# A change to a kernel

A Trainium2 kernel in raw Bass for eight cores. Each change is traced through the code before it is run; then its result is given, and at the end why.

## The inputs

From the reference program:

~~~python
D_MODEL = 2048
BATCH = 2
SEQ = 4096
DEPTH = 1
N_MEM = 256
ATT_HEAD_DIM = 128
ATT_WIDTH = D_MODEL // 2
ATT_HEADS = ATT_WIDTH // ATT_HEAD_DIM
MOBA_BLOCK = 256
MOBA_TOPK = 3
Q_CHUNK = 64
SGU_WIDTH = D_MODEL // 2
SGU_CHUNK = 128
SGU_GROUP_DIM = 128
SGU_GROUPS = SGU_WIDTH // SGU_GROUP_DIM
MEM_HEADS = 4
MEM_WIDTH = D_MODEL // 2
MEM_HEAD_DIM = MEM_WIDTH // MEM_HEADS
N_BRANCH = 3
DN_ALPHA = (2 * DEPTH) ** 0.25
DN_BETA = (8 * DEPTH) ** -0.25
LN_EPS = 1e-5
IN_WIDTHS = (ATT_WIDTH, ATT_WIDTH, ATT_WIDTH, ATT_WIDTH,
             SGU_WIDTH, SGU_WIDTH, SGU_WIDTH,
             MEM_WIDTH, MEM_WIDTH,
             N_BRANCH * D_MODEL)
def setup_inputs(seed: int = 0) -> dict:
    key = jax.random.key(seed)
    ks = jax.random.split(key, 32)
    def nrm(k, shape, fan_in, scale=1.0):
        return jax.random.normal(k, shape, jnp.float32) * (scale * fan_in ** -0.5)
    in_scales = (1.0, 1.0, DN_BETA, 1.0, DN_BETA, DN_BETA, 1.0, 1.0, 1.0, 1.0)
    w_in = jnp.concatenate([nrm(ks[10 + i], (D_MODEL, w), D_MODEL, sc)
                            for i, (w, sc) in enumerate(zip(IN_WIDTHS, in_scales))], axis=1)
    return {
        'x': jax.random.normal(ks[0], (BATCH, SEQ, D_MODEL), jnp.float32),
        'mem': jax.random.normal(ks[1], (BATCH, N_MEM, D_MODEL), jnp.float32),
        'w_in': w_in,
        'w_mem_k': nrm(ks[2], (D_MODEL, MEM_WIDTH), D_MODEL),
        'w_mem_v': nrm(ks[3], (D_MODEL, MEM_WIDTH), D_MODEL, DN_BETA),
        'w_s': nrm(ks[4], (SGU_GROUPS, SGU_CHUNK, SGU_CHUNK), SGU_CHUNK),
        'b_s': 1.0 + 0.1 * jax.random.normal(ks[5], (SGU_GROUPS, SGU_CHUNK), jnp.float32),
        'ln_v_g': 1.0 + 0.02 * jax.random.normal(ks[6], (SGU_WIDTH,), jnp.float32),
        'ln_v_b': 0.02 * jax.random.normal(ks[7], (SGU_WIDTH,), jnp.float32),
        'w_branch_attn': nrm(ks[8], (ATT_WIDTH, D_MODEL), ATT_WIDTH, DN_BETA),
        'w_branch_sgu': nrm(ks[9], (SGU_WIDTH, D_MODEL), SGU_WIDTH, DN_BETA),
        'w_branch_mem': nrm(ks[20], (MEM_WIDTH, D_MODEL), MEM_WIDTH, DN_BETA),
        'w_out': nrm(ks[21], (D_MODEL, D_MODEL), D_MODEL, DN_BETA),
        'ln_g': 1.0 + 0.02 * jax.random.normal(ks[22], (D_MODEL,), jnp.float32),
        'ln_b': 0.02 * jax.random.normal(ks[23], (D_MODEL,), jnp.float32),
    }
~~~

## The kernel

This version passes the check below. Parts that the changes do not touch are left out, as marked.

~~~python
import concourse.bass as bass
import concourse.mybir as mybir
import numpy as np
from contextlib import ExitStack
from concourse.bass_utils import run_bass_kernel_spmd
F32 = mybir.dt.float32
BF16 = mybir.dt.bfloat16
AF = mybir.ActivationFunctionType
ALU = mybir.AluOpType
AX = mybir.AxisListType
BIGM = 1.0e4
SCALE_A = 128.0 ** -0.5
SCALE_C = 256.0 ** -0.5
DN_ALPHA = 2.0 ** 0.25
LN_EPS = 1e-5
KB = 1024
class Sem:
    def __init__(self, handle, name, counts):
        self.handle, self.name, self.n = handle, name, 0
        self.known = counts.get(name)
        self.now = {}
    def up(self, *event, by=1):
        self.n += by
        self.now[event] = self.n
        return by
    def value(self, event):
        return self.known[event] if self.known is not None else 0
class Engine:
    def __init__(self, h):
        self.h, self.past = h, {}
    def wait_ge(self, sem, *event):
        v = sem.value(event)
        if v > self.past.get(sem.name, 0):
            self.h.wait_ge(sem.handle, v)
            self.past[sem.name] = v
class Banks:
    def __init__(self, known):
        self.known, self.now, self.emptied, self.turn = known, {}, {}, {}
    def take(self, pe, ring, tile, *emptied_by):
        i = self.turn.get(ring, 0)
        self.turn[ring] = i + 1
        bank = ring[i % len(ring)]
        for sem, *event in self.emptied.get(bank, ()):
            pe.wait_ge(sem, *event)
        self.emptied[bank] = emptied_by
        self.now[tile] = bank
        return bank
    def of(self, *tile):
        return self.known[tile] if self.known else 0
# ... lines 50 to 65 left out
UNITS = attention_units()
NU = len(UNITS)
LAST = {half: max(i for i, u in enumerate(UNITS) if u[0] == half) for half in range(2)}
FIRST = {half: min(i for i, u in enumerate(UNITS) if u[0] == half) for half in range(2)}
LAG = 4
def k_pos(g, r):
    return g if r == 0 else 8 + 3 * g + r - 1
def build(counts, places):
    nc = bass.Bass("TRN2", target_bir_lowering=False)
    di = lambda name, shape: nc.dram_tensor(name, shape, F32, kind="ExternalInput").ap()
# ... lines 76 to 96 left out
    out_d = nc.dram_tensor("out", [8, 128, 2048], F32, kind="ExternalOutput").ap()
    kT_d = nc.dram_tensor("kT_scr", [8, 128, 4096], BF16).ap()
    v_d = nc.dram_tensor("v_scr", [8, 128, 32, 128], BF16).ap()
    sel_d = nc.dram_tensor("sel_scr", [8, 128, 128], BF16).ap()
    den_d = nc.dram_tensor("den_scr", [8, 2, 4, 512], F32).ap()
    rec_d = nc.dram_tensor("rec_scr", [8, 2, 512], F32).ap()
    with ExitStack() as st:
        sbt = lambda name, shape, dt: st.enter_context(nc.sbuf_tensor(name, shape, dt))
        sems = []
        def sem(name):
            s = Sem(st.enter_context(nc.semaphore(name)), name, counts)
            sems.append(s)
            return s
        banks = Banks(places)
        R_XT = sbt("R_XT", [128, 16 * KB], BF16)
        R_Y = sbt("R_Y", [128, 24 * KB], BF16)
        R_MG = sbt("R_MG", [128, 16 * KB], BF16)
        R_P = sbt("R_P", [128, 42 * KB], BF16)
# ... lines 115 to 132 left out
        PS = [st.enter_context(nc.psum_tensor("ps%d" % i, [128, 512], F32)) for i in range(8)]
        def P(kb, n, dt=BF16):
            o = int(kb * 512)
            return R_P[:, o:o + n] if dt == BF16 else R_P[:, o:o + 2 * n].bitcast(F32)
        xT = R_XT[:, :].rearrange("p (k t) -> p k t", k=16)
        Y = R_Y[:, :].rearrange("p (c t) -> p c t", c=24)
# ... lines 139 to 146 left out
        trilf = P(80, 128, F32)
        kso = [P(32 + 2 * i, 1024) for i in range(4)]
        vso = P(40, 8192).rearrange("p (h t d) -> p h t d", h=8, t=8)
        xc = [P(12 * i, 6144).rearrange("p (k t) -> p k t", k=16) for i in range(2)]
        kst = [P(32 + 6 * i, 3072).rearrange("p (h t) -> p h t", h=8) for i in range(2)]
        vst = [P(44 + 6 * i, 3072).rearrange("p (h t d) -> p h t d", h=8, t=3) for i in range(2)]
        memT = P(24, 4096).rearrange("p (k m) -> p k m", k=16)
        m_w = [1024 - 128 * g for g in range(8)]
        m_off = [2 * sum(m_w[:g]) for g in range(8)]
        mask = P(0, 9216)
        bsb = P(24, 1024, F32)
        mvt = [otmp[:, 128 * i:128 * i + 128].bitcast(BF16) for i in range(2)]
        pT = [P(32 + i, 512) for i in range(8)]
        gu, szg = P(40, 1024), P(42, 1024)
        sz = [P(44 + 2 * i, 1024) for i in range(2)]
        sm = P(48, 128, F32).rearrange("p (t n) -> p t n", t=8)
        sel = P(48.5, 128, F32).rearrange("p (t n) -> p t n", t=8)
        top8 = P(49, 64, F32).rearrange("p (t e) -> p t e", t=8)
        selb, selT = P(49.25, 128), P(49.5, 128)
        mtmp = P(50, 512, F32)
        dsb = [P(52 + 2 * i, 512, F32) for i in range(2)]
        qT = [P(56 + 2 * i, 1024) for i in range(2)]
        kt_sb = [R_MG[:, i * 4096:(i + 1) * 4096] for i in range(2)]
        vh_sb = [R_MG[:, 8192 + i * 4096:8192 + (i + 1) * 4096].rearrange("p (n d) -> p n d", n=32) for i in range(2)]
        mkT = P(76, 2048).rearrange("p (c m) -> p c m", c=8)
        mvv = P(80, 2048).rearrange("p (t c) -> p t c", t=2)
        qc = [P(kb, 2048).rearrange("p (c t) -> p c t", c=2) for kb in (40, 4)]
        szc = [P(8 + 4 * i, 2048).rearrange("p (c t) -> p c t", c=2) for i in range(2)]
        gate = [P(16 + 4 * i, 1024, F32) for i in range(3)]
        wbr_sb = [[P(44 + 6 * p + 2 * br, 1024).rearrange("p (k n) -> p k n", k=8) for br in range(3)] for p in range(2)]
        m0, m1 = rden[:], otmp[:]
        wo_at = [[P(0, 8192), P(28, 8192), P(72, 6144), R_XT[:, 0:8192]][q].rearrange("p (k n) -> p k n", n=512) for q in range(4)]
        wo_end = P(56, 2048).rearrange("p (k n) -> p k n", n=512)
        wo_kc = lambda q, kc: wo_end[:, kc - 12, :] if q == 2 and kc >= 12 else wo_at[q][:, kc, :]
        rr = [R_XT[:, 8192 + i * 4096:12288 + i * 4096].bitcast(F32) for i in range(2)]
        rr += [R_Y[:, i * 4096:(i + 1) * 4096].bitcast(F32) for i in range(4)]
        lng_b, lnb_b = R_Y[:, 16384:20480].bitcast(F32), R_Y[:, 20480:24576].bitcast(F32)
        l_ident, l_tri, l_trilf, l_wst, l_bs, l_memT = [sem("l_" + n) for n in "ident tri trilf wst bs memT".split()]
        l_past, l_addc, l_lnvg, l_lnvb, l_lng, l_lnb = [sem("l_" + n) for n in "past addc lnvg lnvb lng lnb".split()]
        l_xo = [sem("l_xo%d" % i) for i in range(9)]
        l_vg = [[sem("l_vg%d%d" % (half, i)) for i in range(9 - half)] for half in range(2)]
        l_wk = [sem("l_wk%d" % i) for i in range(8)]
        l_va = [[sem("l_va%d%d" % (i, j)) for j in range(2)] for i in range(2)]
        l_xc = [sem("l_xc%d" % i) for i in range(2)]
        l_ws = [sem("l_ws%d" % i) for i in range(4)]
        l_kt = [sem("l_kt%d" % i) for i in range(2)]
        l_vh = [sem("l_vh%d" % i) for i in range(2)]
        l_mask = [sem("l_mask%d" % g) for g in range(8)]
        l_wbr = [[sem("l_wbr%d%d" % (p, br)) for br in range(3)] for p in range(2)]
        l_wo = [[sem("l_wo%d%d" % (q, j)) for j in range(2)] for q in range(4)]
        l_den = [sem("l_den%d" % i) for i in range(2)]
        l_rec = [sem("l_rec%d" % i) for i in range(2)]
        l_rr = [sem("l_rr%d" % i) for i in range(6)]
        st_ko = [sem("st_ko%d" % i) for i in range(4)]
        st_vo = [sem("st_vo%d" % i) for i in range(2)]
        st_k = [sem("st_k%d" % i) for i in range(2)]
        st_v = [[sem("st_v%d%d" % (i, j)) for j in range(2)] for i in range(2)]
        st_sel = sem("st_sel")
        st_den = [sem("st_den%d" % i) for i in range(2)]
        st_rec = [sem("st_rec%d" % i) for i in range(2)]
        st_out = [[sem("st_out%d%d" % (i, j)) for j in range(4 if i == 1 else 2)] for i in range(6)]
        pe_kv, pe_proj, pe_att, pe_mix, pe_mem, pe_br, pe_o = [sem("pe_" + n) for n in "kv proj att mix mem br o".split()]
        act_kv, act_proj, act_exp, act_ln, act_mem, act_vg = [sem("act_" + n) for n in "kv proj exp ln mem vg".split()]
        dve_c, dve_kv, dve_sel, dve_msk, dve_fin, dve_ln, dve_mix, dve_mem, dve_mrg, dve_o, dve_vg = [
            sem("dve_" + n) for n in "c kv sel msk fin ln mix mem mrg o vg".split()]
        W = []
        for c in range(8):
            W += [("q", 0, wA[0])] * (c == 7) + [("mk", c, wmk[c]), ("mv", c, wmv[c])]
        W += [("z", 0, wA[24]), ("zg", 0, wA[48]), ("u", 0, wA[32])]
        for h in range(1, 8):
            W += [("q", h, wA[h]), ("zg", h, wA[48 + h]), ("u", h, wA[32 + h]), ("z", h, wA[24 + h])]
        for c in range(4):
            W += [("qc", 2 * c + i, wA[56 + 2 * c + i]) for i in range(2)] + [("zc", 2 * c + i, wA[64 + 2 * c + i]) for i in range(2)]
        for fc in range(16):
            W += [("g%d" % br, fc, wA[72 + br * 16 + fc]) for br in range(3)]
        slot_of, before_of, last_of = {}, {}, {}
        for i, (n, c, _) in enumerate(W):
            sl = i % 4 if i < 62 else (i - 62) % 3
            slot_of[n, c], before_of[n, c], last_of[sl] = sl, last_of.get(sl), (n, c)
        KV_ON_ACT = lambda t, half: (t + half) % 2 == 0
        PIECES = [[slice(w * j, w * j + w) for j in range(2048 // w)] for w in [1024] * 7 + [512]]
        O_ORDER = [(tt, q) for tt in range(2) for q in range(3)] + [(0, 3), (1, 3)] + [(tt, q) for tt in range(2, 8) for q in range(4)]
        ALL8, SCORES, SIDE, PAIR = tuple(range(8)), (4, 5, 6, 7), (4, 5, 6, 7, 3), (6, 7)
        def pool_program(h):
            e = Engine(h)
            def load_vg(half, i, k0, k1):
                s = l_vg[half][i]
                h.dma_start(out=wB[:, half, k0:k1, :], in_=wBvg[half][:, k0:k1, :]).then_inc(s.handle, s.up(by=16))
            for kc in range(2):
                h.dma_start(out=xT[:, kc:kc + 1, :], in_=xo[0][:, kc:kc + 1, :]).then_inc(l_xo[kc].handle, l_xo[kc].up(by=16))
                load_vg(0, kc, kc, kc + 1)
            load_vg(1, 0, 0, 2)
            for i in range(1, 8):
                h.dma_start(out=xT[:, 2 * i:2 * i + 2, :], in_=xo[i]).then_inc(l_xo[i + 1].handle, l_xo[i + 1].up(by=16))
                load_vg(0, i + 1, 2 * i, 2 * i + 2)
                load_vg(1, i, 2 * i, 2 * i + 2)
            e.wait_ge(l_vg[1][6])
            for hd in range(8):
                if hd == 2:
                    e.wait_ge(l_vg[1][7])
                h.dma_start(out=wk_sb[hd], in_=wA[8 + hd]).then_inc(l_wk[hd].handle, l_wk[hd].up(by=16))
            for half in range(2):
                e.wait_ge(pe_proj, "vg", 3, 7, half)
                for j in range(2):
                    ks = slice(8 * j, 8 * j + 8)
                    s = l_va[half][j]
                    h.dma_start(out=wB[:, half, ks, :], in_=wBva[half][:, ks, :]).then_inc(s.handle, s.up(by=16))
            h.dma_start(out=identb[:], in_=ident_d).then_inc(l_ident.handle, l_ident.up(by=16))
            h.dma_start(out=trib[:], in_=tril_d).then_inc(l_tri.handle, l_tri.up(by=16))
            source = {(n, c): src for n, c, src in W}
            def stream(*names):
                for name, c in names:
                    if before_of[name, c]:
                        e.wait_ge(pe_proj, *before_of[name, c], 1)
                    s = l_ws[slot_of[name, c]]
                    h.dma_start(out=ws[slot_of[name, c]], in_=source[name, c]).then_inc(s.handle, s.up(name, c, by=16))
            e.wait_ge(dve_ln, "vn", 7)
            for g in range(8):
                if g >= 2:
                    e.wait_ge(pe_kv, "v", g - 2, 2, 1)
                h.dma_start(out=xc[g % 2], in_=xc_d[g]).then_inc(l_xc[g % 2].handle, l_xc[g % 2].up(g, by=16))
                if g == 0:
                    h.dma_start(out=memT, in_=memTl).then_inc(l_memT.handle, l_memT.up(by=16))
                if g >= 1:
                    stream(("mk", g - 1), ("mv", g - 1))
            stream(("q", 0), ("mk", 7), ("mv", 7), ("z", 0), ("zg", 0), ("u", 0))
            for hd in range(1, 8):
                stream(("q", hd), ("zg", hd), ("u", hd), ("z", hd))
            def load_wbr(fc):
                for br in range(3):
                    if fc >= 2:
                        e.wait_ge(pe_br, fc - 2, 1, br)
                    s = l_wbr[fc % 2][br]
                    h.dma_start(out=wbr_sb[fc % 2][br], in_=wbr[br, fc]).then_inc(s.handle, s.up(fc, by=16))
            def load_wo(q):
                for j in range(2):
                    s = l_wo[q][j]
                    cut = 12 if q == 2 else 8
                    if j == 0:
                        h.dma_start(out=wo_at[q][:, 0:cut, :], in_=wo[q][:, 0:cut, :]).then_inc(s.handle, s.up(by=16))
                    elif q == 2:
                        h.dma_start(out=wo_end, in_=wo[q][:, 12:16, :]).then_inc(s.handle, s.up(by=16))
                    else:
                        h.dma_start(out=wo_at[q][:, 8:16, :], in_=wo[q][:, 8:16, :]).then_inc(s.handle, s.up(by=16))
            for c in range(4):
                stream(("qc", 2 * c), ("qc", 2 * c + 1), ("zc", 2 * c), ("zc", 2 * c + 1))
                if c == 1:
                    e.wait_ge(dve_fin, 7, 1, "y")
                    e.wait_ge(pe_att, "pv", 7, NU // 4 - 1)
                    load_wbr(0)
                    load_wbr(1)
            stream(("g0", 0), ("g1", 0), ("g2", 0))
            for fc in range(1, 16):
                stream(("g0", fc), ("g1", fc), ("g2", fc))
                if fc + 1 < 16:
                    load_wbr(fc + 1)
                if fc in (3, 6, 9):
                    e.wait_ge(pe_mem, "pv", 3, 1, 1)
                    e.wait_ge(dve_mem, 3, 1, "y1")
                    load_wo(fc // 3 - 1)
            e.wait_ge(pe_proj, "g2", 15, 1)
            load_wo(3)
        def sp_program(h):
            e = Engine(h)
            e.wait_ge(l_vg[1][7])
            h.dma_start(out=past_s[:], in_=past_d.rearrange("p (t n) -> p t n", t=8)).then_inc(l_past.handle, l_past.up(by=16))
            h.dma_start(out=addc[:], in_=addc_d.rearrange("p (t n) -> p t n", t=8)).then_inc(l_addc.handle, l_addc.up(by=16))
            h.dma_start(out=lnvg_b, in_=lnvg_d.partition_broadcast(128)).then_inc(l_lnvg.handle, l_lnvg.up(by=16))
            h.dma_start(out=lnvb_b, in_=lnvb_d.partition_broadcast(128)).then_inc(l_lnvb.handle, l_lnvb.up(by=16))
            h.dma_start(out=wst, in_=wsT_d).then_inc(l_wst.handle, l_wst.up(by=16))
            h.dma_start(out=trilf, in_=tril_d).then_inc(l_trilf.handle, l_trilf.up(by=16))
            for hd in range(8):
                e.wait_ge(act_kv, "ko", hd)
                e.wait_ge(dve_kv, "ko", hd)
                h.dma_start(out=kT_d[hd][:, 0:1024], in_=kso[hd % 4]).then_inc(st_ko[hd % 4].handle, st_ko[hd % 4].up(hd, by=16))
            for half in range(2):
                e.wait_ge(act_kv, "vo", 6 if half == 0 else 7, half)
                e.wait_ge(dve_kv, "vo", 7 if half == 0 else 6, half)
                h.dma_start(out=v_d[4 * half:4 * half + 4, :, 0:8, :].rearrange("h p n d -> p h n d"), in_=vso[:, 4 * half:4 * half + 4]).then_inc(
                    st_vo[half].handle, st_vo[half].up(by=16))
            for g in range(8):
                e.wait_ge(act_kv, "k", g, 6)
                e.wait_ge(dve_kv, "k", g, 7)
                p0 = 1024 + 384 * g
                h.dma_start(out=kT_d[:, :, p0:p0 + 384].rearrange("h d t -> d h t"), in_=kst[g % 2]).then_inc(st_k[g % 2].handle, st_k[g % 2].up(g, by=16))
                for half in range(2):
                    e.wait_ge(act_kv, "v", g, 2 if half == 0 else 1, half)
                    e.wait_ge(dve_kv, "v", g, 1 if half == 0 else 2, half)
                    n0 = 8 + 3 * g
                    s = st_v[g % 2][half]
                    h.dma_start(out=v_d[4 * half:4 * half + 4, :, n0:n0 + 3, :].rearrange("h p n d -> p h n d"), in_=vst[g % 2][:, 4 * half:4 * half + 4]).then_inc(
                        s.handle, s.up(g, by=16))
                    if g == 7 and half == 0:
                        store_sel(h, e, 0)
            def load_kt(hd):
                h.dma_start(out=kt_sb[hd % 2], in_=kT_d[hd]).then_inc(l_kt[hd % 2].handle, l_kt[hd % 2].up(hd, by=16))
            def load_vh(hd):
                h.dma_start(out=vh_sb[hd % 2], in_=v_d[hd]).then_inc(l_vh[hd % 2].handle, l_vh[hd % 2].up(hd, by=16))
            def load_mask(hd, g):
                if hd >= 1:
                    e.wait_ge(dve_msk, hd - 1, max(i for i, u in enumerate(UNITS) if any(k[0] == g for k, _, _ in u[2])))
                e.wait_ge(st_sel, hd)
                src = sel_d[hd].rearrange("(n t) q -> n (t q)", t=8)[2 * g:2 * g + 2, 128 * g:1024].partition_broadcast(128)
                dst = mask[:, m_off[g]:m_off[g] + 2 * m_w[g]].rearrange("p (a w) -> p a w", a=2)
                h.dma_start(out=dst, in_=src).then_inc(l_mask[g].handle, l_mask[g].up(hd, by=16))
            for i in range(4):
                e.wait_ge(st_ko[i], 4 + i)
            e.wait_ge(st_k[0], 6)
            e.wait_ge(st_k[1], 7)
            e.wait_ge(pe_proj, "mv", 7, 1)
            h.dma_start(out=bsb, in_=bs_d.partition_broadcast(128)).then_inc(l_bs.handle, l_bs.up(by=16))
            e.wait_ge(pe_kv, "v", 7, 2, 0)
            load_kt(0)
            for g in range(3):
                load_mask(0, g)
            e.wait_ge(pe_kv, "v", 7, 2, 1)
            for half in range(2):
                e.wait_ge(st_vo[half])
                for p in range(2):
                    e.wait_ge(st_v[p][half], 6 + p)
            load_vh(0)
            for g in range(3, 8):
                load_mask(0, g)
            def turn_sums(hd, half):
                e.wait_ge(dve_fin, hd, half, "d")
                s = st_den[half]
                h.dma_start(out=den_d[hd, half], in_=dsb[half][0:128:32, :]).then_inc(s.handle, s.up(hd, by=16))
                e.wait_ge(s, hd)
                h.dma_start(out=dq[:, half], in_=den_d[hd, half].rearrange("j (p q) -> p j q", q=16)).then_inc(l_den[half].handle, l_den[half].up(hd, by=16))
            def hand_round(hd, half):
                e.wait_ge(dve_fin, hd, half, "r")
                s = st_rec[half]
                h.dma_start(out=rec_d[hd, half:half + 1].rearrange("o (p q) -> (o p) q", q=16), in_=rq[:, half, 1]).then_inc(s.handle, s.up(hd, by=16))
                e.wait_ge(s, hd)
                h.dma_start(out=dsb[half], in_=rec_d[hd, half].partition_broadcast(128)).then_inc(
                    l_rec[half].handle, l_rec[half].up(hd, by=16))
            for hd in range(8):
                nxt = hd + 1
                turn_sums(hd, 0)
                if nxt < 8:
                    if hd >= 1:
                        e.wait_ge(pe_att, "pv", hd - 1, NU // 4 - 1)
                    load_kt(nxt)
                    load_vh(nxt)
                hand_round(hd, 0)
                turn_sums(hd, 1)
                if nxt < 8:
                    store_sel(h, e, nxt)
                    for g in range(3):
                        load_mask(nxt, g)
                hand_round(hd, 1)
                if nxt < 8:
                    for g in range(3, 8):
                        load_mask(nxt, g)
            e.wait_ge(pe_proj, "g2", 15, 1)
            for tt in range(6):
                if tt == 2:
                    for br in range(3):
                        e.wait_ge(pe_br, 15, 1, br)
                h.dma_start(out=rr[tt], in_=xown[tt]).then_inc(l_rr[tt].handle, l_rr[tt].up(tt, by=16))
                if tt == 2:
                    h.dma_start(out=lng_b, in_=lng_d.partition_broadcast(128)).then_inc(l_lng.handle, l_lng.up(by=16))
                    h.dma_start(out=lnb_b, in_=lnb_d.partition_broadcast(128)).then_inc(l_lnb.handle, l_lnb.up(by=16))
            for tt in range(8):
                sl = tt % 6
                for j, cs in enumerate(PIECES[tt]):
                    e.wait_ge(dve_o, "y", tt, j)
                    s = st_out[sl][j]
                    h.dma_start(out=out_d[tt][:, cs], in_=rr[sl][:, cs]).then_inc(s.handle, s.up(tt, by=16))
                if tt < 2:
                    for j in range(len(PIECES[tt])):
                        e.wait_ge(st_out[sl][j], tt)
                    h.dma_start(out=rr[sl], in_=xown[tt + 6]).then_inc(l_rr[sl].handle, l_rr[sl].up(tt + 6, by=16))
            for tt in range(2, 8):
                for j in range(len(PIECES[tt])):
                    e.wait_ge(st_out[tt % 6][j], tt)
        def store_sel(h, e, hd):
            e.wait_ge(dve_sel, hd, "selT")
            h.dma_start(out=sel_d[hd], in_=selT).then_inc(st_sel.handle, st_sel.up(hd, by=16))
        def pe_program(h):
            e = Engine(h)
            def vg_bank(four, tt, half):
                who = (act_vg, tt, half) if four == 0 else (dve_vg, four, tt, half)
                return banks.take(e, ALL8, ("vg", four, tt, half), who)
            for four in range(4):
                for i in (2 * four, 2 * four + 1):
                    for ks in ([(0,), (1,)] if i == 0 else [(2 * i, 2 * i + 1)]):
                        n = ks[0] if i == 0 else i + 1
                        e.wait_ge(l_xo[n])
                        e.wait_ge(l_vg[0][n])
                        for tt in range(8):
                            if ks[0] == 4 * four:
                                vg_bank(four, tt, 0)
                            for kc in ks:
                                m = h.matmul(PS[tt][:, :], lhsT=xT[:, kc, tt * 128:(tt + 1) * 128], rhs=wB[:, 0, kc, :], start=kc == 4 * four, stop=kc == 4 * four + 3)
                            if ks[-1] == 4 * four + 3:
                                m.then_inc(pe_proj.handle, pe_proj.up("vg", four, tt, 0))
                for i in (2 * four, 2 * four + 1):
                    e.wait_ge(l_vg[1][i])
                for tt in range(8):
                    vg_bank(four, tt, 1)
                    for kc in range(4 * four, 4 * four + 4):
                        m = h.matmul(PS[tt][:, :], lhsT=xT[:, kc, tt * 128:(tt + 1) * 128], rhs=wB[:, 1, kc, :], start=kc == 4 * four, stop=kc == 4 * four + 3)
                    m.then_inc(pe_proj.handle, pe_proj.up("vg", four, tt, 1))
            for hd in range(8):
                e.wait_ge(l_wk[hd])
                for half in range(2):
                    who = act_kv if half == 0 else dve_kv
                    b = banks.take(e, ALL8, ("ko", hd, half), (who, "ko", hd), (dve_kv, "kor", hd, half))
                    for kc in range(16):
                        i = h.matmul(PS[b][:, :], lhsT=wk_sb[hd][:, kc, :], rhs=xT[:, kc, half * 512:(half + 1) * 512], start=kc == 0, stop=kc == 15)
                    i.then_inc(pe_kv.handle, pe_kv.up("ko", hd, half))
            for half in range(2):
                for tt in range(8):
                    who = act_kv if KV_ON_ACT(tt, half) else dve_kv
                    b = banks.take(e, ALL8, ("vo", tt, half), (who, "vo", tt, half))
                    for kc in range(16):
                        e.wait_ge(l_va[half][kc // 8])
                        i = h.matmul(PS[b][:, :], lhsT=xT[:, kc, tt * 128:(tt + 1) * 128], rhs=wB[:, half, kc, :], start=kc == 0, stop=kc == 15)
                    i.then_inc(pe_kv.handle, pe_kv.up("vo", tt, half))
            bank_of = {}
            def proj(ring, name, c, half, ks=range(16)):
                sl = slot_of[name, c]
                if ks[0] == 0:
                    e.wait_ge(l_ws[sl], name, c)
                    if name in ("q", "qc"):
                        who = (act_kv if half == 0 else dve_kv, name, c, half)
                    else:
                        who = (act_proj, name, c, half)
                    bank_of[name] = banks.take(e, ring, (name, c, half), who)
                for kc in ks:
                    i = h.matmul(PS[bank_of[name]][:, :], lhsT=ws[sl][:, kc, :], rhs=xT[:, kc, half * 512:(half + 1) * 512], start=kc == 0, stop=kc == 15)
                if ks[-1] == 15:
                    i.then_inc(pe_proj.handle, pe_proj.up(name, c, half))
            def block_scores(ring, hd):
                e.wait_ge(act_kv, "q", hd, 0)
                e.wait_ge(dve_kv, "q", hd, 1)
                e.wait_ge(dve_kv, "kmb")
                b = banks.take(e, ring, ("sb", hd), (dve_sel, hd, "sm"))
                for tt in range(8):
                    i = h.matmul(PS[b][:, tt * 16:(tt + 1) * 16], lhsT=qT[hd % 2][:, tt * 128:(tt + 1) * 128], rhs=kmb[:, hd, :], start=True, stop=True)
                i.then_inc(pe_att.handle, pe_att.up("sb", hd))
            def transpose_sel(ring, hd):
                e.wait_ge(l_ident)
                e.wait_ge(dve_sel, hd, "selb")
                b = banks.take(e, ring, ("selT", hd), (dve_sel, hd, "selT"))
                h.transpose(out=PS[b][:, 0:64].bitcast(BF16), in_=selb, identity=identb[:]).then_inc(pe_att.handle, pe_att.up("selT", hd))
            def mix(ring, g):
                for hb in range(2):
                    e.wait_ge(dve_ln, "vn", 7)
                    e.wait_ge(dve_c, "wcb")
                    b = banks.take(e, ring, ("mix", g, hb), (dve_mix, g, hb, "b"))
                    for t4 in range(4):
                        tt = hb * 4 + t4
                        i = h.matmul(PS[b][:, t4 * 128:(t4 + 1) * 128], lhsT=Y[:, 8 + g, tt * 128:(tt + 1) * 128], rhs=wcb[:, g, :], start=True, stop=True)
                    i.then_inc(pe_mix.handle, pe_mix.up(g, hb))
            for g in range(8):
                if g == 7:
                    proj(ALL8, "q", 0, 0)
                    proj(ALL8, "q", 0, 1)
                e.wait_ge(l_xc[g % 2], g)
                for hd in range(8):
                    who = (act_kv if hd % 2 == 0 else dve_kv, "k", g, hd)
                    b = banks.take(e, ALL8, ("k", g, hd), who, (dve_kv, "kr", g, hd))
                    for kc in range(16):
                        i = h.matmul(PS[b][:, 0:384], lhsT=wk_sb[hd][:, kc, :], rhs=xc[g % 2][:, kc, :], start=kc == 0, stop=kc == 15)
                    i.then_inc(pe_kv.handle, pe_kv.up("k", g, hd))
                e.wait_ge(l_memT)
                for name in ("mk", "mv"):
                    sl = slot_of[name, g]
                    e.wait_ge(l_ws[sl], name, g)
                    b = banks.take(e, ALL8, (name, g), (act_mem, name, g))
                    for kc in range(16):
                        i = h.matmul(PS[b][:, 0:256], lhsT=ws[sl][:, kc, :], rhs=memT[:, kc, :], start=kc == 0, stop=kc == 15)
                    i.then_inc(pe_proj.handle, pe_proj.up(name, g, 1))
                for half in range(2):
                    for t in range(3):
                        who = act_kv if KV_ON_ACT(t, half) else dve_kv
                        b = banks.take(e, ALL8, ("v", g, t, half), (who, "v", g, t, half))
                        for kc in range(16):
                            i = h.matmul(PS[b][:, :], lhsT=xc[g % 2][:, kc, t * 128:(t + 1) * 128], rhs=wB[:, half, kc, :], start=kc == 0, stop=kc == 15)
                        i.then_inc(pe_kv.handle, pe_kv.up("v", g, t, half))
                        if (t, half) == (0, 0):
                            turn_mv(h, e, g)
# ... lines 531 to 541 left out
            def score(hd, ui):
                e.wait_ge(l_kt[hd % 2], hd)
                b = banks.take(e, SCORES, ("s", hd, ui), (act_exp, hd, ui))
                c = 0
                for (g, r), x0, x1 in UNITS[ui][2]:
                    k = k_pos(g, r) * 128
                    i = h.matmul(PS[b][:, c:c + x1 - x0], lhsT=kt_sb[hd % 2][:, k:k + 128], rhs=qT[hd % 2][:, x0:x1], start=True, stop=True)
                    c += x1 - x0
                i.then_inc(pe_att.handle, pe_att.up("s", hd, ui))
            def pv(hd, ui):
                half, g, parts = UNITS[ui]
                e.wait_ge(l_vh[hd % 2], hd)
                if ui == FIRST[half]:
                    banks.take(e, (half,), ("o", hd, half), (dve_fin, hd, half, "o"))
                e.wait_ge(dve_msk, hd, ui)
                first, last = ui == FIRST[half], ui == LAST[half]
                p, base = pT[(hd * NU + ui) % 8], 512 * half
                c = 0
                for n, ((kg, r), x0, x1) in enumerate(parts):
                    end = last and n == len(parts) - 1
                    h.matmul(PS[half][:, x0 - base:x1 - base], lhsT=vh_sb[hd % 2][:, k_pos(kg, r), :], rhs=p[:, c:c + x1 - x0], start=first and n == 0, stop=end)
# ... lines 563 to 565 left out
            def sums(hd, four):
                half = UNITS[4 * four][0]
                first, last, base = 4 * four == FIRST[half], 4 * four + 3 == LAST[half], 512 * half
                if first:
                    banks.take(e, (2,), ("d", hd, half), (dve_fin, hd, half, "d"))
                for n in range(4):
                    for j in range(4):
                        _, g, parts = UNITS[4 * four + j]
                        if g is None and n == 0:
                            x0, x1, c = base, base + 512, 0
# ... lines 576 to 608 left out
            def score_c(hc, half, mt):
                for dc in range(2):
                    e.wait_ge(act_kv, "qc", 2 * hc + dc, 0)
                    e.wait_ge(dve_kv, "qc", 2 * hc + dc, 1)
                e.wait_ge(act_mem, "mk", 7)
                b = banks.take(e, SIDE, ("sc", hc, half, mt), (act_mem, hc, half, mt))
                for dc in range(2):
                    i = h.matmul(PS[b][:, :], lhsT=mkT[:, 2 * hc + dc, mt * 128:(mt + 1) * 128], rhs=qc[hc % 2][:, dc, half * 512:(half + 1) * 512], start=dc == 0, stop=dc == 1)
                i.then_inc(pe_mem.handle, pe_mem.up("s", hc, half, mt))
            def pv_c(hc, half, mt):
                e.wait_ge(dve_mem, "mv", 7)
                e.wait_ge(act_mem, hc, half, mt)
                if mt == 0:
                    for dc in range(2):
                        banks.take(e, (dc,), ("oc", hc, half, dc), (dve_mem, hc, half, "o%d" % dc))
                    banks.take(e, (2,), ("dc", hc, half), (dve_mem, hc, half, "r"))
                p = pT[hc * 4 % 8 + half * 2 + mt]
                for dc in range(2):
                    h.matmul(PS[dc][:, :], lhsT=mvv[:, mt, (2 * hc + dc) * 128:(2 * hc + dc + 1) * 128], rhs=p, start=mt == 0, stop=mt == 1)
                i = h.matmul(PS[2][:, :], lhsT=onesb[:], rhs=p, start=mt == 0, stop=mt == 1)
                i.then_inc(pe_mem.handle, pe_mem.up("pv", hc, half, mt))
# ... lines 630 to 665 left out
        def turn_mv(h, e, c):
            e.wait_ge(act_mem, "mv", c)
            b = banks.take(e, ALL8, ("mvT", c), (dve_mem, "mv", c))
            turned = PS[b][:, 0:128].bitcast(BF16)
            for mt in range(2):
                e.wait_ge(l_ident)
                i = h.transpose(out=turned[:, mt * 128:(mt + 1) * 128], in_=mvt[c % 2][:, mt * 128:(mt + 1) * 128], identity=identb[:])
            i.then_inc(pe_mem.handle, pe_mem.up("mvT", c))
        def act_program(h):
# ... lines 675 to 686 left out
            for hd in range(8):
                if hd >= 4:
                    e.wait_ge(st_ko[hd % 4], hd - 4)
                e.wait_ge(pe_kv, "ko", hd, 0)
                h.copy(out=kso[hd % 4][:, 0:512], in_=PS[banks.of("ko", hd, 0)][:, :]).then_inc(act_kv.handle, act_kv.up("ko", hd))
                if hd == 0:
                    e.wait_ge(dve_ln, "mv")
                    h.activation(out=rstd[:], in_=mvs[:, :, 1], func=AF.Sqrt, bias=LN_EPS, scale=1.0).then_inc(act_ln.handle, act_ln.up("v"))
            for half in range(2):
                for tt in range(8):
                    if KV_ON_ACT(tt, half):
                        e.wait_ge(pe_kv, "vo", tt, half)
                        h.copy(out=vso[:, 4 * half:4 * half + 4, tt, :], in_=PS[banks.of("vo", tt, half)][:, :].rearrange("p (a b) -> p a b", a=4)).then_inc(
                            act_kv.handle, act_kv.up("vo", tt, half))
            def q_in(hd):
                if hd >= 2:
                    e.wait_ge(pe_att, "s", hd - 2, NU - 1)
                e.wait_ge(pe_proj, "q", hd, 0)
                h.copy(out=qT[hd % 2][:, 0:512], in_=PS[banks.of("q", hd, 0)][:, :]).then_inc(act_kv.handle, act_kv.up("q", hd, 0))
            def gated(name, c, dst, func):
                for half in range(2):
                    e.wait_ge(pe_proj, name, c, half)
                    h.activation(out=dst[:, half * 512:(half + 1) * 512], in_=PS[banks.of(name, c, half)][:, :], func=func).then_inc(
                        act_proj.handle, act_proj.up(name, c, half))
            for g in range(8):
# ... lines 712 to 718 left out
                for hd in range(0, 8, 2):
                    if g >= 2:
                        e.wait_ge(st_k[g % 2], g - 2)
                    e.wait_ge(pe_kv, "k", g, hd)
                    h.copy(out=kst[g % 2][:, hd, :], in_=PS[banks.of("k", g, hd)][:, 0:384]).then_inc(act_kv.handle, act_kv.up("k", g, hd))
                e.wait_ge(dve_c, "wcb")
# ... lines 725 to 730 left out
                for half in range(2):
                    for t in range(3):
                        if KV_ON_ACT(t, half):
                            if g >= 2:
                                e.wait_ge(st_v[g % 2][half], g - 2)
                            e.wait_ge(pe_kv, "v", g, t, half)
                            h.copy(out=vst[g % 2][:, 4 * half:4 * half + 4, t, :], in_=PS[banks.of("v", g, t, half)][:, :].rearrange("p (a b) -> p a b", a=4)).then_inc(
                                act_kv.handle, act_kv.up("v", g, t, half))
# ... lines 739 to 745 left out
            def qc_in(c):
                hc = c // 2
                if hc >= 2:
                    e.wait_ge(pe_mem, "s", hc - 2, 1, 1)
                elif hc == 0:
                    e.wait_ge(dve_mix, 7, 1, "y")
                e.wait_ge(pe_proj, "qc", c, 0)
                h.copy(out=qc[hc % 2][:, c % 2, 0:512], in_=PS[banks.of("qc", c, 0)][:, :]).then_inc(act_kv.handle, act_kv.up("qc", c, 0))
            for hd in range(8):
                nxt = hd + 1
                for ui, (half, g, parts) in enumerate(UNITS):
                    w = sum(x1 - x0 for _, x0, x1 in parts)
                    k = hd * NU + ui
# ... lines 759 to 775 left out
            def zc_in(c):
                hc = c // 2
                if hc >= 2:
                    e.wait_ge(dve_mem, hc - 2, 1, "y1")
                gated("zc", c, szc[hc % 2][:, c % 2, :], AF.Silu)
            def exp_c(hc, half, mt):
                k = hc * 4 + half * 2 + mt
                if k >= 8:
                    e.wait_ge(pe_mem, "pv", hc - 2, half, mt)
                else:
                    e.wait_ge(pe_att, "pv", 7, NU // 4 - 1)
                e.wait_ge(pe_mem, "s", hc, half, mt)
                h.activation(out=pT[k % 8], in_=PS[banks.of("sc", hc, half, mt)][:, :], func=AF.Exp, scale=SCALE_C).then_inc(
                    act_mem.handle, act_mem.up(hc, half, mt))
            def gate_in(br, fc, half):
                if fc >= 1:
                    e.wait_ge(dve_mrg, fc - 1, half, "m%d" % br)
                e.wait_ge(pe_proj, "g%d" % br, fc, half)
                h.activation(out=gate[br][:, half * 512:(half + 1) * 512], in_=PS[banks.of("g%d" % br, fc, half)][:, :], func=AF.Sigmoid).then_inc(
                    act_proj.handle, act_proj.up("g%d" % br, fc, half))
# ... lines 796 to 829 left out
        def dve_program(h):
# ... lines 831 to 871 left out
            for hd in range(8):
                for half in range(2):
                    ps = PS[banks.of("ko", hd, half)]
                    e.wait_ge(pe_kv, "ko", hd, half)
                    if half == 1:
                        if hd >= 4:
# ... lines 878 to 884 left out
            for half in range(2):
                for tt in range(8):
                    if not KV_ON_ACT(tt, half):
                        e.wait_ge(pe_kv, "vo", tt, half)
                        h.tensor_copy(out=vso[:, 4 * half:4 * half + 4, tt, :], in_=PS[banks.of("vo", tt, half)][:, :].rearrange("p (a b) -> p a b", a=4)).then_inc(
                            dve_kv.handle, dve_kv.up("vo", tt, half))
            def q_in(hd):
                if hd >= 2:
                    e.wait_ge(pe_att, "s", hd - 2, NU - 1)
                e.wait_ge(pe_proj, "q", hd, 1)
                h.tensor_copy(out=qT[hd % 2][:, 512:1024], in_=PS[banks.of("q", hd, 1)][:, :]).then_inc(dve_kv.handle, dve_kv.up("q", hd, 1))
            def select(hd):
                past_scores(hd)
                three_best(hd)
                seen_blocks(hd)
            def past_scores(hd):
                up = lambda what: dve_sel.up(hd, what)
                e.wait_ge(pe_att, "sb", hd)
                if hd >= 1:
                    e.wait_ge(dve_sel, hd - 1, "selT")
                else:
                    for half in range(2):
                        e.wait_ge(st_v[0][half], 6)
                h.tensor_tensor(out=sm, in0=PS[banks.of("sb", hd)][:, 0:128].rearrange("p (t n) -> p t n", t=8), in1=past_s[:], op=ALU.mult).then_inc(dve_sel.handle, up("sm"))
                e.wait_ge(dve_sel, hd, "sm")
                e.wait_ge(dve_c, "pm1")
                h.tensor_tensor(out=sm, in0=sm, in1=pm1[:], op=ALU.add).then_inc(dve_sel.handle, up("sm1"))
            def three_best(hd):
                up = lambda what: dve_sel.up(hd, what)
                e.wait_ge(dve_sel, hd, "sm1")
                for tt in range(8):
                    h.max(out=top8[:, tt, :], in_=sm[:, tt, :]).then_inc(dve_sel.handle, up(("top", tt)))
                e.wait_ge(dve_sel, hd, ("top", 7))
                h.tensor_tensor(out=sel, in0=sm, in1=top8[:, :, 2:3].broadcast_to([128, 8, 16]), op=ALU.is_ge).then_inc(dve_sel.handle, up("ge"))
            def seen_blocks(hd):
                up = lambda what: dve_sel.up(hd, what)
                e.wait_ge(dve_sel, hd, "ge")
                h.tensor_tensor(out=sel, in0=sel, in1=past_s[:], op=ALU.mult).then_inc(dve_sel.handle, up("sel"))
                e.wait_ge(dve_sel, hd, "sel")
                if hd >= 1:
                    e.wait_ge(pe_att, "selT", hd - 1)
                e.wait_ge(l_addc)
                h.tensor_tensor(out=selb.rearrange("p (n t) -> p t n", n=16), in0=sel, in1=addc[:], op=ALU.add).then_inc(dve_sel.handle, up("selb"))
            def turned_sel(hd):
                if hd >= 1:
                    e.wait_ge(st_sel, hd - 1)
                e.wait_ge(pe_att, "selT", hd)
                h.tensor_copy(out=selT, in_=PS[banks.of("selT", hd)][:, 0:64].bitcast(BF16)).then_inc(dve_sel.handle, dve_sel.up(hd, "selT"))
            def memory_v(c):
                e.wait_ge(pe_mem, "mvT", c)
                h.tensor_copy(out=mvv[:, :, c * 128:(c + 1) * 128], in_=PS[banks.of("mvT", c)][:, 0:128].bitcast(BF16).rearrange("p (a b) -> p a b", a=2)).then_inc(
                    dve_mem.handle, dve_mem.up("mv", c))
            for g in range(8):
# ... lines 938 to 944 left out
                for hd in range(8):
                    ps = PS[banks.of("k", g, hd)]
                    e.wait_ge(pe_kv, "k", g, hd)
                    if hd % 2 == 1:
                        if g >= 2:
# ... lines 950 to 960 left out
                for half in range(2):
                    for t in range(3):
# ... lines 963 to 966 left out
                        if not KV_ON_ACT(t, half):
                            if g >= 2:
                                e.wait_ge(st_v[g % 2][half], g - 2)
                            e.wait_ge(pe_kv, "v", g, t, half)
                            h.tensor_copy(out=vst[g % 2][:, 4 * half:4 * half + 4, t, :], in_=PS[banks.of("v", g, t, half)][:, :].rearrange("p (a b) -> p a b", a=4)).then_inc(
                                dve_kv.handle, dve_kv.up("v", g, t, half))
# ... lines 973 to 995 left out
            def seen(hd, ui):
                half, g, parts = UNITS[ui]
                p = pT[(hd * NU + ui) % 8]
                e.wait_ge(act_exp, hd, ui)
                if g is None:
                    e.wait_ge(l_tri)
                    v = p.rearrange("p (a b) -> p a b", a=4)
                    h.tensor_tensor(out=v, in0=v, in1=trib[:].unsqueeze(1).broadcast_to([128, 4, 128]), op=ALU.mult).then_inc(dve_msk.handle, dve_msk.up(hd, ui))
                    return
                e.wait_ge(l_mask[g], hd)
                c = 0
                for n, ((kg, r), x0, x1) in enumerate(parts):
                    w, o = x1 - x0, m_off[g] + (m_w[g] if r >= 2 else 0) + x0 - 128 * g
                    two = r == 2 and len(parts) > 1
                    if r == 3 and len(parts) > 1:
                        continue
                    if two:
                        v = p[:, c:c + 2 * w].rearrange("p (a b) -> p a b", a=2)
                        m = mask[:, o:o + w].unsqueeze(1).broadcast_to([128, 2, w])
                    else:
                        v, m = p[:, c:c + w], mask[:, o:o + w]
                    c += 2 * w if two else w
                    end = c == sum(b - a for _, a, b in parts)
                    h.tensor_tensor(out=v, in0=v, in1=m, op=ALU.mult).then_inc(dve_msk.handle, dve_msk.up(hd, ui) if end else dve_msk.up(hd, ui, n))
            def take_sums(hd, half):
                e.wait_ge(pe_att, "pv", hd, LAST[half] // 4)
                if hd >= 1:
                    e.wait_ge(dve_fin, hd - 1, half, "o")
                h.tensor_copy(out=dsb[half], in_=PS[2][:, :]).then_inc(dve_fin.handle, dve_fin.up(hd, half, "d"))
            def invert_sums(hd, half):
                if hd >= 1:
                    e.wait_ge(st_rec[half], hd - 1)
                e.wait_ge(l_den[half], hd)
                h.reduce_sum(out=rq[:, half, 0], in_=dq[:, half].rearrange("p j q -> p q j"), axis=AX.X).then_inc(dve_fin.handle, dve_fin.up(hd, half, "q"))
                e.wait_ge(dve_fin, hd, half, "q")
                h.reciprocal(out=rq[:, half, 1], in_=rq[:, half, 0]).then_inc(dve_fin.handle, dve_fin.up(hd, half, "r"))
            def finish(hd, half):
                cs = slice(half * 512, half * 512 + 512)
                e.wait_ge(pe_att, "pv", hd, LAST[half] // 4)
                e.wait_ge(l_rec[half], hd)
                if half == 1:
                    e.wait_ge(dve_fin, hd, 0, "y")
                elif hd >= 1:
                    e.wait_ge(dve_fin, hd - 1, 1, "y")
                h.tensor_tensor(out=otmp[:], in0=PS[half][:, :], in1=dsb[half], op=ALU.mult).then_inc(dve_fin.handle, dve_fin.up(hd, half, "o"))
                e.wait_ge(dve_fin, hd, half, "o")
                e.wait_ge(act_proj, "z", hd, 1)
                h.tensor_tensor(out=Y[:, hd, cs], in0=otmp[:], in1=sz[hd % 2][:, cs], op=ALU.mult).then_inc(dve_fin.handle, dve_fin.up(hd, half, "y"))
            def qc_in(c):
                hc = c // 2
                if hc >= 2:
                    e.wait_ge(pe_mem, "s", hc - 2, 1, 1)
                elif hc == 0:
                    e.wait_ge(dve_mix, 7, 1, "y")
                e.wait_ge(pe_proj, "qc", c, 1)
                h.tensor_copy(out=qc[hc % 2][:, c % 2, 512:1024], in_=PS[banks.of("qc", c, 1)][:, :]).then_inc(dve_kv.handle, dve_kv.up("qc", c, 1))
# ... lines 1052 to 1128 left out
            for tt, q in O_ORDER:
# ... lines 1130 to 1142 left out
                e.wait_ge(l_lng)
                for j, cs in enumerate(PIECES[tt]):
                    h.scalar_tensor_tensor(out=r[:, cs], in0=r[:, cs], scalar=mvs[:, tt, 0:1], in1=lng_b[:, cs], op0=ALU.subtract, op1=ALU.mult).then_inc(
                        dve_o.handle, dve_o.up("g", tt, j))
# ... lines 1147 to 1149 left out
                e.wait_ge(l_lnb)
                for j, cs in enumerate(PIECES[tt]):
                    h.scalar_tensor_tensor(out=r[:, cs], in0=r[:, cs], scalar=rstd[:, tt:tt + 1], in1=lnb_b[:, cs], op0=ALU.mult, op1=ALU.add).then_inc(
                        dve_o.handle, dve_o.up("y", tt, j))
        with nc.Block() as block:
            @block.sync
            def _(h):
                sp_program(h)
            @block.scalar
            def _(h):
                act_program(h)
            @block.vector
            def _(h):
                dve_program(h)
            @block.gpsimd
            def _(h):
                pool_program(h)
            @block.tensor
            def _(h):
                pe_program(h)
        return nc, {s.name: s.now for s in sems}, banks.now
def build_program():
    _, counts, places = build({}, {})
    return build(counts, places)[0]
def _core_rows(c):
    b, j = c // 4, c % 4
    own = [512 * g + 128 * j for g in range(8)]
    rest = [[512 * g + 128 * t for t in (j ^ 1, 2 - 2 * (j // 2), 3 - 2 * (j // 2))] for g in range(8)]
    return b, own, rest
_CONST = {}
def _consts():
    if _CONST:
        return _CONST
    s = np.arange(128)[:, None]
    t = np.arange(128)[None, :]
    _CONST.update(ident=np.eye(128, dtype=np.float32), tril=(s <= t).astype(np.float32))
    return _CONST
def _lay_A(w):
    K, C = w.shape
    return np.ascontiguousarray(w.reshape(K // 128, 128, C // 128, 128).transpose(2, 1, 0, 3))
def _lay_B(w):
    K, C = w.shape
    return np.ascontiguousarray(w.reshape(K // 128, 128, C // 512, 512).transpose(2, 1, 0, 3))
# ... lines 1193 to 1232 left out
_NC = []
def kernel(**inputs):
# ... lines 1235 to 1240 left out
    for c in range(8):
        b, own, _ = _core_rows(c)
        o = np.asarray(res.results[c]["out"]).reshape(8, 128, 2048)
        for t, r in enumerate(own):
            out[b, r:r + 128] = o[t]
    return out
~~~

## The check

Each version is built for the chip and then run in the instruction-level simulator with its race detector on. The run must end, and the outputs must be finite and agree with the reference within bounds. A version can fail by a data race, a semaphore race, a deadlock, NaN or inf, wrong values, a read of memory that it has not written, or a refusal by the build. The simulator fills memory that was never written with NaN and refuses most reads of bytes that still belong to an earlier tile.

## Change 1, to the kernel above

~~~diff
--- before.py
+++ after.py
@@ -269,9 +269,21 @@
                     h.dma_start(out=memT, in_=memTl).then_inc(l_memT.handle, l_memT.up(by=16))
                 if g >= 1:
                     stream(("mk", g - 1), ("mv", g - 1))
+            def load_mask(hd, g):
+                if hd >= 1:
+                    e.wait_ge(dve_msk, hd - 1, max(i for i, u in enumerate(UNITS) if any(k[0] == g for k, _, _ in u[2])))
+                e.wait_ge(st_sel, hd)
+                src = sel_d[hd].rearrange("(n t) q -> n (t q)", t=8)[2 * g:2 * g + 2, 128 * g:1024].partition_broadcast(128)
+                dst = mask[:, m_off[g]:m_off[g] + 2 * m_w[g]].rearrange("p (a w) -> p a w", a=2)
+                h.dma_start(out=dst, in_=src).then_inc(l_mask[g].handle, l_mask[g].up(hd, by=16))
             stream(("q", 0), ("mk", 7), ("mv", 7), ("z", 0), ("zg", 0), ("u", 0))
+            e.wait_ge(pe_kv, "v", 7, 2, 0)
+            for g in range(8):
+                load_mask(0, g)
             for hd in range(1, 8):
                 stream(("q", hd), ("zg", hd), ("u", hd), ("z", hd))
+                for g in range(8):
+                    load_mask(hd, g)
             def load_wbr(fc):
                 for br in range(3):
                     if fc >= 2:
@@ -342,13 +354,6 @@
                 h.dma_start(out=kt_sb[hd % 2], in_=kT_d[hd]).then_inc(l_kt[hd % 2].handle, l_kt[hd % 2].up(hd, by=16))
             def load_vh(hd):
                 h.dma_start(out=vh_sb[hd % 2], in_=v_d[hd]).then_inc(l_vh[hd % 2].handle, l_vh[hd % 2].up(hd, by=16))
-            def load_mask(hd, g):
-                if hd >= 1:
-                    e.wait_ge(dve_msk, hd - 1, max(i for i, u in enumerate(UNITS) if any(k[0] == g for k, _, _ in u[2])))
-                e.wait_ge(st_sel, hd)
-                src = sel_d[hd].rearrange("(n t) q -> n (t q)", t=8)[2 * g:2 * g + 2, 128 * g:1024].partition_broadcast(128)
-                dst = mask[:, m_off[g]:m_off[g] + 2 * m_w[g]].rearrange("p (a w) -> p a w", a=2)
-                h.dma_start(out=dst, in_=src).then_inc(l_mask[g].handle, l_mask[g].up(hd, by=16))
             for i in range(4):
                 e.wait_ge(st_ko[i], 4 + i)
             e.wait_ge(st_k[0], 6)
@@ -357,16 +362,12 @@
             h.dma_start(out=bsb, in_=bs_d.partition_broadcast(128)).then_inc(l_bs.handle, l_bs.up(by=16))
             e.wait_ge(pe_kv, "v", 7, 2, 0)
             load_kt(0)
-            for g in range(3):
-                load_mask(0, g)
             e.wait_ge(pe_kv, "v", 7, 2, 1)
             for half in range(2):
                 e.wait_ge(st_vo[half])
                 for p in range(2):
                     e.wait_ge(st_v[p][half], 6 + p)
             load_vh(0)
-            for g in range(3, 8):
-                load_mask(0, g)
             def turn_sums(hd, half):
                 e.wait_ge(dve_fin, hd, half, "d")
                 s = st_den[half]
@@ -392,12 +393,7 @@
                 turn_sums(hd, 1)
                 if nxt < 8:
                     store_sel(h, e, nxt)
-                    for g in range(3):
-                        load_mask(nxt, g)
                 hand_round(hd, 1)
-                if nxt < 8:
-                    for g in range(3, 8):
-                        load_mask(nxt, g)
             e.wait_ge(pe_proj, "g2", 15, 1)
             for tt in range(6):
                 if tt == 2:
~~~

### Trace

1. Hunks in order.
   - Pool: `load_mask` is redefined in `pool_program`. After `stream(("q", 0), ... ("u", 0))` it waits `pe_kv "v",7,2,0` and issues eight mask loads for head 0. Each later head's stream is followed by eight more. Touched: `mask`, `sel_d`, `l_mask[g]`, `st_sel`, `dve_msk`.
   - SP: `load_mask` is deleted, with the calls for g 0..2 and 3..7 of head 0 and those around `hand_round(hd, 1)`. The SP wait `pe_kv "v",7,2,1` remains there.

2. Address of the mask. `mask = P(0, 9216)` covers elements 0..9215 of `R_P`. `m_w` is 1024, 896, 768, 640, 512, 384, 256, 128. `m_off` is 0, 2048, 3840, 5376, 6656, 7680, 8448, 8960, ending at 9216. `xc[0]` is elements 0..6143 and `xc[1]`, `P(12, 6144)`, is 6144..12287. Masks 0..2 end at 5376, inside `xc[0]`. Mask 3 is 5376..6655 and crosses into `xc[1]`; masks 4..7 lie wholly in `xc[1]`.

3. Who still reads `xc[1]`? At g=7 PE uses `xc[g % 2]` = `xc[1]`, in the order half 0 t 0,1,2, then half 1 t 0,1,2, with `lhsT=xc[g % 2][:, kc, t * 128:(t + 1) * 128]`. The increment `("v",7,2,0)` ends half 0; three groups of sixteen matmuls follow. In `xc[1]`, chunk kc starts at 6144+384*kc, so masks 3..7 overwrite chunks 0..7, which every half 1 group reads.

4. Does the new Pool wait cover those reads? It names `pe_kv "v",7,2,0`, three increments short of `("v",7,2,1)`. The old SP code put `pe_kv "v",7,2,1` between masks 0..2 and 3..7; Pool receives no copy. A wait left on the SP queue does not hold Pool.

5. Can an earlier Pool wait supply the order? In `W`, q0 is index 14, mk7 15, mv7 16, z0 17, zg0 18, u0 19. With slots modulo four, z0 waits for mv6, zg0 for q0, u0 for mk7. All of these precede the g=7 value matmuls on PE, so none covers half 1.

6. Can `st_sel` for head 0 supply it? SP stores that selection after the g=7 half 0 value store and before its half 1 waits (`if g == 7 and half == 0`), on `dve_sel 0,"selT"`. That result needs the block scores and the transpose on PE, and `st_v[0]` from g=6. The PE calls placing them are in left-out lines 531 to 541, so their exact place is not known. The printed chain names no completion of `("v",7,2,1)`. The SP position, ahead of half 1, fits a transpose issued among the half 1 groups. This rests partly on unseen lines and leaves a small doubt.

7. Masks 0..2: the last reader of `xc[0]` is g=6, whose `("v",6,2,1)` precedes `("v",7,2,0)` on PE, and the Trainium skill's TensorE page says matmuls complete in program order. Closed for these three.

8. Could Pool block the weights? For head 1, Pool streams q1, zg1, u1, z1, then waits for `dve_msk 0` and `st_sel 1`. Selection 1 needs q1, already issued. q2 follows mask (1,7), which needs only the end of head 0's masking. For head 7, the waits are on head 6, and qc weights follow. No printed line makes head hd-1 need stream hd+1; the side-work order is left out. No cycle shows.

9. Semaphores and data of later heads. The `st_sel` increment for hd follows DVE's `e.wait_ge(st_sel, hd - 1)` in `turned_sel`, so the stores are serial. `l_mask[g]` has one increment per head, and its next load waits on `dve_msk` of that head. `sel_d[hd]` is read after the full 16-step increment. A plain bf16 copy is a legal Pool DMA. These close.

10. Removed waits on SP: `load_kt` and `load_vh` keep `pe_att "pv"`, and the `rr` loads keep `pe_proj` and `pe_br`. None relied on `dve_msk` for its own destination.

11. Weighing: the fault is at masks 3..7 of head 0. Pool's DMA writes chunks of `xc[1]` that PE still reads for half 1 of g=7, with no printed wait between. Wrong values in the v projection could follow, but the race detector meets the unordered write first. The only doubt is whether the unseen selection steps come after the final value group.

Verdict before the run: it fails with a data race (chance of passing: 6 in 100).

### Result

The version failed with a data race.

~~~text
RaceCondition: Single-core race (core 0)
WRITE(R_P) without proper synchronization with prior op READ(R_P) which is PE instruction #2842, but this WRITE is only synchronized with PE instructions through #2841. The current op is SDMA packets on SWDGE queue 0 (qPoolDynamic) engines 0,1,2,3,4,5,6,7,8,9,10,11,12,13,14,15 (#72 on engine 0).
Prior Instruction I-8206 :  PE Matmult out=[dt.float32@ps2_set:[[512, 128], [1, 512]]] in=[dt.bfloat16@R_MG_set+8192:[[16384, 128], [1, 512]], dt.bfloat16@R_P_set+6272:[[43008, 128], [1, 128]]] start_tensor_calc=True stop_tensor_calc=False tile_size=(128, 128) tile_position=(0, 0) 
Current Instruction I-4614 :  PL DMACopy out=[dt.bfloat16@R_P_set+5376:[[43008, 128], [640, 2], [1, 640]]] in=[dt.bfloat16@sel_scr_set+6528:[[0, 128], [1024, 2], [1, 640]]] queue=qPoolDynamic mode=Copy oob_is_err=True cce_op=AluOpType.bypass single_packet=False ant_dge_precooked=False  update:S[l_mask3]+=16
~~~

## Trying a fix

Steps 3, 4 and 11 found this. The write at 5376 is mask 3 of head 0 on `qPoolDynamic`; PE's read at 6272 = 6144 + 128 is `xc[1]`, kc 0, t 1, half 1. Order is needed from `("v",7,2,1)` before mask 3; masks 0..2 need none.

~~~diff
--- before.py
+++ after.py
@@ -280,4 +280,6 @@
             e.wait_ge(pe_kv, "v", 7, 2, 0)
             for g in range(8):
+                if g == 3:
+                    e.wait_ge(pe_kv, "v", 7, 2, 1)
                 load_mask(0, g)
             for hd in range(1, 8):
~~~

The wait puts the last half 1 group of g=7 before masks 3..7, the only ones that touch `xc[1]`. Masks 0..2 stay behind the end of `xc[0]`. It is a plain wait on a monotone PE count, so no total changes. The new risk is a deadlock if PE needs `q1` before that group; every weight through `u0` is issued already, so this is unlikely. The order of the left-out side work in later heads remains the larger doubt. Chance of passing: 85 in 100.

The patched version passed the check.

The run confirms the new wait closes the reported race and raises no deadlock; the patched version was not run on a chip. The patch cures the fault: mask 3 and everything behind it on Pool's queue, `("q", 1)` included, follow `("v",7,2,1)`, while masks 0..2 keep their early issue. It gives up any overlap of masks 3..7 and those weights with half 1. Changing Pool's first wait to `("v",7,2,1)` would also serve, but holds masks 0..2.

## Why change 1 failed

Engines run in parallel and need a semaphore between them; the Trainium skill's architecture page calls unsynced access to the same memory a real hazard. In the passing kernel, SP's `e.wait_ge(pe_kv, "v", 7, 2, 1)` stood between masks 0..2 and 3..7. It stayed on SP, where it does not hold Pool's mask loads for head 0. A chip could therefore compute wrong v blocks (not run).

The trace in hindsight. The verdict before the run was right. Step 4 decided it, on step 2's offsets.

Step 8 says mask (1,7) "needs only the end of head 0's masking"; `load_mask` also has `e.wait_ge(st_sel, hd)`, here head 1. Its "For head 7, the waits are on head 6" leaves out the same wait, there on `st_sel` of head 7.

Step 6 rested on left-out lines. The message settles its doubt: ordering reaches #2841, not the next PE instruction, which reads `xc[1]`. The patched version keeps Pool's later mask loads and passes, so the matters of steps 7 to 10 raised no fault in the simulator.

To carry over. When DMA loads move to another engine's queue, check that each wait the old loads relied on moves with them, unless the new queue already has that order, and compare each destination's range with the last readers of the buffer it overlays.
